# A change to a kernel

A Trainium2 kernel in Tile. Each change is traced through the code before it is run; then its result is given, and at the end why.

## The inputs

From the reference program:

~~~python
D_MODEL = 1024
BATCH = 1
SEQ = 512
DEPTH = 1
CHUNK = 64
Q_BLOCK = 128
D_FF = 2816
FFN_RES_WEIGHT = 0.5
ADA_SUBLAYERS = 3
ADA_WIDTH = ADA_SUBLAYERS * 3 * D_MODEL
MLA_HEADS = 8
MLA_Q_RANK = 256
MLA_KV_RANK = 128
MLA_NOPE = 64
MLA_ROPE = 32
MLA_V = 64
ROPE_THETA = 10000.0
CA_HEADS = 8
CA_HEAD_DIM = 64
CA_LEFT_CHUNKS = 8
CA_BAND = CA_LEFT_CHUNKS + 1
MAX_REL_DIST = 256
CA_WIDTH = CA_HEADS * CA_HEAD_DIM
MLA_OUT_WIDTH = MLA_HEADS * MLA_V
W_IN_COLS = MLA_Q_RANK + MLA_KV_RANK + MLA_ROPE + 3 * CA_WIDTH + 2 * D_MODEL
EPS = 1e-6
NEG_INF = -1e30
kernel_name = "hybrid_mla_chunkattn_macaron_adaln"
_drawn_inputs = setup_inputs
def setup_inputs(seed: int = 0) -> dict:
    key = jax.random.key(seed)
    ks = jax.random.split(key, 24)
    L, D = DEPTH, D_MODEL
    def w(k, shape, fan_in, mult=1.0):
        return jax.random.normal(k, shape, jnp.float32) * (mult * fan_in ** -0.5)
    def gain(k, shape):
        return 1.0 + 0.1 * jax.random.normal(k, shape, jnp.float32)
    offsets = jax.random.randint(ks[2], (BATCH, 1), 0, 64, dtype=jnp.int32) * CHUNK
    positions = offsets + jnp.arange(SEQ, dtype=jnp.int32)[None, :]
    return {
        "x": jax.random.normal(ks[0], (BATCH, SEQ, D), jnp.float32),
        "c": jax.random.normal(ks[1], (BATCH, D), jnp.float32),
        "positions": positions,
        "w_ada": w(ks[3], (L, D, ADA_WIDTH), D),
        "b_ada": 0.1 * jax.random.normal(ks[4], (L, ADA_WIDTH), jnp.float32),
        "ffn1_norm": gain(ks[5], (L, D)),
        "ffn1_w_in": w(ks[6], (L, D, 2 * D_FF), D),
        "ffn1_w_out": w(ks[7], (L, D_FF, D), D_FF),
        "mix_norm": gain(ks[8], (L, D)),
        "w_in": w(ks[9], (L, D, W_IN_COLS), D),
        "mla_q_norm": gain(ks[10], (L, MLA_Q_RANK)),
        "mla_w_uq": w(ks[11], (L, MLA_Q_RANK, MLA_HEADS * (MLA_NOPE + MLA_ROPE)), MLA_Q_RANK),
        "mla_kv_norm": gain(ks[12], (L, MLA_KV_RANK)),
        "mla_w_ukv": w(ks[13], (L, MLA_KV_RANK, MLA_HEADS * (MLA_NOPE + MLA_V)), MLA_KV_RANK),
        "rel_bias": 0.5 * jax.random.normal(ks[14], (L, 2 * MAX_REL_DIST + 1, CA_HEADS), jnp.float32),
        "w_branch_a": w(ks[15], (L, MLA_OUT_WIDTH, D), MLA_OUT_WIDTH),
        "w_branch_b": w(ks[16], (L, CA_WIDTH, D), CA_WIDTH),
        "w_out": w(ks[17], (L, D, D), D),
        "ffn2_norm": gain(ks[18], (L, D)),
        "ffn2_w_in": w(ks[19], (L, D, 2 * D_FF), D),
        "ffn2_w_out": w(ks[20], (L, D_FF, D), D_FF),
        "final_norm": gain(ks[21], (D,)),
    }
def setup_inputs(seed=0):
    import zlib
    import numpy as np
    out = dict(_drawn_inputs(seed))
    spreads = {}
    factors = {'mix_norm': 2.803, 'mla_q_norm': 8.0, 'mla_kv_norm': 3.27}
    for name, (base, spread) in spreads.items():
        noise = np.random.default_rng([zlib.crc32(name.encode()), seed]).standard_normal(out[name].shape)
        drawn = base * np.exp(spread * noise) if base else spread * noise
        out[name] = __import__('jax').numpy.asarray(drawn.astype(out[name].dtype))
    for name, factor in factors.items():
        out[name] = (out[name] * factor).astype(out[name].dtype)
    return out
~~~

## The kernel

This version passes the check below. Parts that the changes do not touch are left out, as marked.

~~~python
import math
from contextlib import ExitStack
import numpy as np
import concourse.bass as bass
import concourse.tile as tile
from concourse import mybir
from concourse.masks import make_identity
F32 = mybir.dt.float32
F32R = mybir.dt.float32r
I32 = mybir.dt.int32
AF = mybir.ActivationFunctionType
ALU = mybir.AluOpType
AX = mybir.AxisListType
PSUM = bass.MemoryType.PSUM
P = 128
S = 512
D = 1024
NT = S // P
KT = D // P
FF = 2816
NF = FF // P
F0 = 3
HEADS = 8
NOPE, ROPE = 64, 32
QD = NOPE + ROPE
HROPE = ROPE // 2
LAT = 256 + 128 + 32
EPS = 1e-6
BIG = 1e30
MLA_SCALE = QD ** -0.5
CA_SCALE = 64 ** -0.5
COL_FFN1, COL_MIX, COL_FFN2, COL_Q, COL_KV, COL_C = 0, 8, 16, 24, 26, 27
NCOL = 35
def split_bits(value, bits, parts):
    out = []
    for _ in range(parts - 1):
        _, e = math.frexp(value)
        q = 2.0 ** (e - bits)
        piece = math.floor(value / q) * q
        out.append(piece)
        value -= piece
    out.append(float(np.float32(value)))
    return out
class Block:
    def __init__(self, tc, io, ctx):
        self.tc, self.nc, self.io = tc, tc.nc, io
        nc = self.nc
        self.fix = ctx.enter_context(tc.tile_pool(name="fix", bufs=1))
        self.ring = ctx.enter_context(tc.tile_pool(name="ring", bufs=3))
        self.ps = ctx.enter_context(tc.tile_pool(name="ps", bufs=2, space=PSUM))
        fix = self.fix
        self.x = fix.tile([P, NT, D], F32, tag="x16", name="x_sb")
        dram = ctx.enter_context(tc.tile_pool(name="dram", bufs=1, space=bass.MemoryType.DRAM))
        self.x_home = [dram.tile([P, D], F32, name=f"x_home{t}") for t in range(NT)]
        self.hH = fix.tile([P, KT, S], F32R, name="h_hi")
        self.hL = fix.tile([P, KT, S], F32R, name="h_lo")
        self.ident = fix.tile([P, P], F32, name="ident")
        self.ones = fix.tile([P, P], F32R, name="ones")
        self.cols = fix.tile([P, NCOL], F32, name="cols_sb")
        self.cact = fix.tile([P, KT], F32, name="cact")
        self.neghalf = fix.tile([P, 4], F32, name="neghalf")
        self.scale = [fix.tile([P, KT], F32, name=f"scale{i}") for i in range(3)]
        self.shift = [fix.tile([P, KT], F32, name=f"shift{i}") for i in range(3)]
        self.cos = fix.tile([P, NT, HROPE], F32, name="cos_sb")
        self.sin = fix.tile([P, NT, HROPE], F32, name="sin_sb")
        self.ss = fix.tile([P, NT, 2], F32, name="ss")
        self.rstd = fix.tile([P, NT], F32, name="rstd")
        make_identity(nc, self.ident)
        nc.gpsimd.memset(self.ones.bitcast(F32), 1.0)
        nc.gpsimd.memset(self.neghalf, -0.5)
    def bank(self, tag):
        return self.ps.tile([P, 512], F32, tag=tag, name="ps_" + tag, bufs={"mm": 3, "o": 1}.get(tag, 2))
    def sc4(self, shape=(P, D), dtype=F32):
        return self.ring.tile(list(shape), dtype, tag="sc4", name="sc4")
    def raw(self, n, src):
        t = self.ring.tile([P, n], F32, tag="raw", name="raw", bufs=4)
        self.nc.sync.dma_start(t, src)
        return t
    def split(self, src, hi, lo, low_engine=None):
        nc = self.nc
        nc.scalar.copy(hi, src)
        (low_engine or nc.vector).tensor_tensor(lo, src, hi.bitcast(F32), op=ALU.subtract)
    def unit(self, n, src, low_engine=None):
        raw = self.raw(n, src)
        hi = self.ring.tile([P, n], F32R, tag="wh", name="wh")
        lo = self.ring.tile([P, n], F32R, tag="wl", name="wl")
        self.split(raw, hi, lo, low_engine or self.low_engine)
        return hi, lo
    def mm3(self, ps, lhs, rhs, start, stop):
        (lh, ll), (rh, rl) = lhs, rhs
        mm = self.nc.tensor.matmul
        mm(ps, lh, rh, start=start, stop=False)
        mm(ps, lh, rl, start=False, stop=False)
        mm(ps, ll, rh, start=False, stop=stop)
    def rsqrt(self, out, mean):
        nc = self.nc
        n = mean.shape[-1]
        nc.gpsimd.tensor_tensor(out, mean, self.neghalf[:, :n], op=ALU.pow)
    def square_half(self, t, hf, junk):
        self.nc.scalar.activation(
            junk, self.x[:, t, hf * 512:(hf + 1) * 512], AF.Square,
            scale=1.0 / 32.0, accum_out=self.ss[:, t, hf:hf + 1])
    def token_rstd(self, t):
        nc = self.nc
        nc.vector.tensor_scalar(self.ss[:, t, 0:1], self.ss[:, t, 0:1], EPS, None, op0=ALU.add)
        nc.vector.tensor_tensor(self.ss[:, t, 0:1], self.ss[:, t, 0:1], self.ss[:, t, 1:2], op=ALU.add)
        self.rsqrt(self.rstd[:, t:t + 1], self.ss[:, t, 0:1])
    def norm_token(self, t, which, xn):
# ... lines 109 to 122 left out
        ts = slice(t * P, (t + 1) * P)
        self.split(h32, self.hH[:, :, ts], self.hL[:, :, ts])
    def ada_init(self, acc, n, src):
        self.nc.gpsimd.memset(acc[:, :n], 0.0)
        self.nc.scalar.dma_start(acc[0:1, :n], src)
    def ada_step(self, acc, j, w):
        self.nc.vector.scalar_tensor_tensor(acc, w, self.cact[:, j:j + 1], acc, op0=ALU.mult, op1=ALU.add)
    def ada_columns(self, acc, n, tag="t"):
        nc = self.nc
        res = self.ring.tile([P, KT], F32, tag="adac", name="adac", bufs=2)
        for g in range(0, n, 4):
            m = min(4, n - g)
            pt = self.bank(tag)
            for j in range(m):
                nc.tensor.transpose(pt[:, j * P:(j + 1) * P], acc[:, (g + j) * P:(g + j + 1) * P], self.ident)
            nc.vector.tensor_reduce(
                res[:, g:g + m], pt[:, :m * P].rearrange("p (j c) -> p j c", j=m), axis=AX.X, op=ALU.add)
        return res
    def ada_rows(self, acc, out):
        nc = self.nc
        hi, lo = self.sc4(dtype=F32R), self.sc4(dtype=F32R)
        self.split(acc, hi, lo)
        for hf in range(2):
            cs = slice(hf * 512, (hf + 1) * 512)
            ps = self.bank("t")
            nc.tensor.matmul(ps, self.ones, hi[:, cs], start=True, stop=False)
            nc.tensor.matmul(ps, self.ones, lo[:, cs], start=False, stop=True)
            nc.scalar.mul(out[:, cs], ps, 0.5)
    def ada_vector(self, pool, vec):
        io = self.io
        acc = pool.tile([P, D], F32, tag="ada", name="ada_acc")
# ... lines 154 to 157 left out
        layer, kind = divmod(vec, 3)
        if kind == 2:
            self.gate[layer] = self.fix.tile([P, D], F32, tag="gate", name="gate_bc", bufs=2)
# ... lines 161 to 168 left out
    def vectors(self, pool, vecs):
        for vec in vecs:
            yield from self.ada_vector(pool, vec)
    @staticmethod
    def advance(gen, n):
        for _ in range(n):
            next(gen, None)
    def set_scale(self, layer, ks, res):
        col = (COL_FFN1, COL_MIX, COL_FFN2)[layer]
        self.nc.vector.scalar_tensor_tensor(
            self.scale[layer][:, ks], res, 1.0, self.cols[:, col + ks.start:col + ks.stop],
            op0=ALU.add, op1=ALU.mult)
    def rope_angles(self):
        nc, io = self.nc, self.io
        n = NT * HROPE
        work = self.sc4((P, 4, n))
        pos_i = self.ring.tile([P, NT], I32, tag="posi", name="pos_i", bufs=1)
# ... lines 186 to 203 left out
        sin = self.sin.rearrange("p t f -> p (t f)")
        cos = self.cos.rearrange("p t f -> p (t f)")
        nc.scalar.activation(sin, ang, AF.Sin)
        nc.scalar.activation(q, ang, AF.Sin, scale=0.5)
        nc.vector.tensor_tensor(q, q, q, op=ALU.mult)
        nc.vector.tensor_scalar(cos, q, -2.0, 1.0, op0=ALU.mult, op1=ALU.add)
    def start(self, pool):
        nc, io = self.nc, self.io
        nc.scalar.dma_start(self.cols, io["cols"])
        xns = []
        for t in range(NT):
            nc.sync.dma_start(self.x[:, t], io["x"][t * P:(t + 1) * P])
            xn = pool.tile([P, D], F32, tag="act", name="xn0", bufs=NF)
# ... lines 217 to 223 left out
        for k in range(KT):
            acc = pool.tile([P, D], F32, tag="act", name="ada0", bufs=NF)
# ... lines 226 to 244 left out
    def swiglu(self, pool, psg, psu):
        nc = self.nc
        sc = self.sc4((P, 2, S))
        nc.scalar.activation(sc[:, 0], psg, AF.Silu)
        nc.vector.tensor_tensor(sc[:, 1], sc[:, 0], psu, op=ALU.mult)
        act = pool.tile([P, 2, S], F32R, tag="act", name="act", bufs=NF)
        self.split(sc[:, 1], act[:, 0], act[:, 1])
        return act
    def ffn_up(self, pool, w1, fs, side, early=0):
        jobs = [(f, gu) for f in fs for gu in range(2)]
        ps, units, acts = {}, {}, []
        def mms(job, ns):
            hi, lo = units[job]
            for k in range(KT):
                cs = slice(k * P, (k + 1) * P)
                self.mm3(ps[job][:, ns], (hi[:, cs], lo[:, cs]), (self.hH[:, k, ns], self.hL[:, k, ns]),
                         k == 0, k == KT - 1)
# ... lines 262 to 277 left out
        return acts
    def down(self, lhs, nk, w2, gate, tail, after):
        nc = self.nc
        nu = nk // 2
        def mms(u, unit, t, ps):
            hi, lo = unit
            for j in range(2):
                k = 2 * u + j
                cs = slice(j * 512, (j + 1) * 512)
                self.mm3(ps[t], lhs(k, t), (hi[:, cs], lo[:, cs]), k == 0, k == nk - 1)
        for hf in range(2):
            cs = slice(hf * 512, (hf + 1) * 512)
            ps = [self.bank(tag) for tag in (("mm", "mm", "mm", "o") if hf else ("s", "s", "t", "t"))]
            held = []
            for u in range(nu):
                unit = self.unit(D, w2[hf][:, 2 * u:2 * u + 2])
                if u < nu - tail:
                    for t in range(NT):
                        mms(u, unit, t, ps)
                else:
                    held.append((u, unit))
            for t in range(NT):
                for u, unit in held:
                    mms(u, unit, t, ps)
                y32 = self.sc4()
                y = y32[:, cs]
                nc.vector.tensor_tensor(y, ps[t], gate[:, cs], op=ALU.mult)
                nc.vector.tensor_tensor(self.x[:, t, cs], self.x[:, t, cs], y, op=ALU.add)
                self.square_half(t, hf, y)
                if hf:
                    self.token_rstd(t)
                    after(t, y32)
    def v_parts(self, mp, v, h):
        nc = self.nc
        vs = mp.tile([P, NT, P], F32R, tag="vs", name="vs", bufs=2)
        o = (h % 2) * 64
        src = v[:, :, h * 64:(h + 1) * 64]
        hi, lo = vs[:, :, o:o + 64], vs[:, :, 64 - o:128 - o]
        nc.scalar.copy(hi, src)
        nc.gpsimd.tensor_tensor(lo, src, hi.bitcast(F32), op=ALU.subtract)
        return vs
    def attend(self, mp, h, scores, mask, v, out):
        nc = self.nc
        probs = self.sc4((P, 10 * P))
        st = mp.tile([P, 16], F32, tag="stat", name="stat", bufs=3)
        offs = []
        for qi in range(NT):
            n = (qi + 1) * P
            o = P * (qi * (qi + 1) // 2)
            offs.append(o)
            s = self.bank("s")
            scores(s, qi, n)
            p = probs[:, o:o + n]
            low, tot, inv = (st[:, 4 * qi + i:4 * qi + i + 1] for i in range(3))
            nc.vector.tensor_tensor_reduce(
                p, s[:, :n], mask[:, (NT - 1 - qi) * P:], 1.0, 3.0e38, ALU.add, ALU.min, low)
            nc.scalar.activation(p, p, AF.Exp, scale=-1.0, bias=low, accum_out=tot)
            nc.vector.reciprocal(inv, tot)
            nc.vector.tensor_scalar(p, p, inv, None, op0=ALU.mult)
        vs = self.v_parts(mp, v, h)
        o = self.bank("o")
        for kb in range(NT):
            n = (NT - kb) * P
            pt = self.bank("t")
            for i, qi in enumerate(range(kb, NT)):
                nc.tensor.transpose(
                    pt[:, i * P:(i + 1) * P], probs[:, offs[qi] + kb * P:offs[qi] + (kb + 1) * P], self.ident)
            ph = mp.tile([P, 512], F32R, tag="pt_hi", name="pt_hi", bufs=2)
            pl = mp.tile([P, 512], F32R, tag="pt_lo", name="pt_lo", bufs=2)
            nc.scalar.copy(ph[:, :n], pt[:, :n])
            nc.vector.tensor_tensor(pl[:, :n], pt[:, :n], ph[:, :n].bitcast(F32), op=ALU.subtract)
            nc.tensor.matmul(o[:, kb * P:], vs[:, kb], ph[:, :n], start=kb == 0, stop=False)
            nc.tensor.matmul(o[:, kb * P:], vs[:, kb], pl[:, :n], start=False, stop=kb == NT - 1)
        if h % 2 == 0:
            self.o32 = mp.tile([P, 512], F32, tag="o32", name="o32", bufs=2)
        b = (h % 2) * 64
        main, rest = slice(b, b + 64), slice(64 - b, 128 - b)
        nc.scalar.copy(self.o32[main], o[rest])
        nc.vector.tensor_tensor(self.o32[main], o[main], self.o32[main], op=ALU.add)
        if h % 2:
            self.split(self.o32, out[0][:, h // 2], out[1][:, h // 2])
    def project(self, ps, src):
        hi, lo = self.unit(D, src)
        for k in range(KT):
            cs = slice(k * P, (k + 1) * P)
            self.mm3(ps, (hi[:, cs], lo[:, cs]), (self.hH[:, k], self.hL[:, k]), k == 0, k == KT - 1)
    def latents(self, mp, t, wlat, lat_hi, lat_lo, kpe):
        nc = self.nc
        ts = slice(t * P, (t + 1) * P)
        ps = self.bank("s")
        for k in range(KT):
            self.mm3(ps[:, :LAT], (self.hH[:, k, ts], self.hL[:, k, ts]), (wlat[k // 4][0][:, k % 4], wlat[k // 4][1][:, k % 4]),
                     k == 0, k == KT - 1)
        st = mp.tile([P, 16], F32, tag="stat", name="stat", bufs=3)
        lat = self.sc4((P, 2, 384))
        nc.scalar.activation(lat[:, 0, :256], ps[:, :256], AF.Square, scale=1.0 / 16.0, accum_out=st[:, 0:1])
        nc.scalar.activation(lat[:, 0, 256:], ps[:, 256:384], AF.Square, accum_out=st[:, 1:2])
        nc.vector.tensor_scalar(st[:, 1:2], st[:, 1:2], 1.0 / 128.0, None, op0=ALU.mult)
        nc.vector.tensor_scalar(st[:, 0:2], st[:, 0:2], EPS, None, op0=ALU.add)
        self.rsqrt(st[:, 2:4], st[:, 0:2])
        nc.vector.tensor_scalar(lat[:, 0, :256], ps[:, :256], st[:, 2:3], None, op0=ALU.mult)
        nc.vector.tensor_scalar(lat[:, 0, 256:], ps[:, 256:384], st[:, 3:4], None, op0=ALU.mult)
        nc.scalar.copy(kpe[:, t], ps[:, 384:LAT])
        pt = self.bank("mm")
        for j in range(3):
            js = slice(j * P, (j + 1) * P)
            nc.tensor.transpose(pt[:, js], lat[:, 0, js], self.ident)
            nc.scalar.mul(lat[:, 1, js], pt[:, js], self.cols[:, COL_Q + j:COL_Q + j + 1])
        self.split(lat[:, 1].rearrange("p (j c) -> p j c", j=3), lat_hi[:, :, ts], lat_lo[:, :, ts])
    def rotate(self, mp, v, cos, sin, shape):
        x1, x2 = v
        rot = mp.tile([P, 4] + shape, F32, tag="rot", name="rot", bufs=1)
        a, b, c, d = (rot[:, i] for i in range(4))
        tt = self.nc.gpsimd.tensor_tensor
        tt(a, x1, cos, op=ALU.mult)
        tt(b, x2, sin, op=ALU.mult)
        tt(c, x1, sin, op=ALU.mult)
        tt(d, x2, cos, op=ALU.mult)
        tt(x1, a, b, op=ALU.subtract)
        tt(x2, c, d, op=ALU.add)
    def x6(self, shape, dtype, name):
        return self.mp.tile(shape, dtype, tag="x6", name=name, bufs=4)
    def x8(self, shape, dtype, name):
        return self.mp.tile(shape, dtype, tag="x8", name=name, bufs=5)
    def mla_inputs(self, wlat):
        nc, io, mp = self.nc, self.io, self.mp
        lat_hi, lat_lo = (self.x6([P, 3, S], F32R, "lat_" + p) for p in "hl")
        kpe = mp.tile([P, NT, ROPE], F32, name="kpe")
        for t in range(NT):
            nc.scalar.dma_start(self.x_home[t], self.x[:, t])
            self.latents(mp, t, wlat, lat_hi, lat_lo, kpe)
        for t in range(NT):
            self.rotate(mp, (kpe[:, t, :HROPE], kpe[:, t, HROPE:]), self.cos[:, t], self.sin[:, t], [HROPE])
        q_tok = [self.x6([P, 2, 768], F32, "q_tok") for _ in range(2)]
        k_tok = self.x8([P, NT, 512], F32, "k_tok")
        v_a = mp.tile([P, NT, 512], F32, tag="v", name="v_a", bufs=1)
        wq = [self.unit(768, io["w_uq"][:, k]) for k in range(2)]
        for t in range(NT):
            ts = slice(t * P, (t + 1) * P)
            q = q_tok[t // 2][:, t % 2]
            for g in range(2):
                ps = self.bank("mm")
                gs = slice(g * 384, (g + 1) * 384)
                for k in range(2):
                    self.mm3(ps[:, :384], (lat_hi[:, k, ts], lat_lo[:, k, ts]), (wq[k][0][:, gs], wq[k][1][:, gs]),
                             k == 0, k == 1)
                nc.scalar.mul(q[:, gs], ps[:, :384], -MLA_SCALE)
            v = q.rearrange("p (h d) -> p h d", h=HEADS)
            cos = self.cos[:, t].unsqueeze(1).to_broadcast([P, HEADS, HROPE])
            sin = self.sin[:, t].unsqueeze(1).to_broadcast([P, HEADS, HROPE])
            self.rotate(mp, (v[:, :, NOPE:NOPE + HROPE], v[:, :, NOPE + HROPE:]), cos, sin, [HEADS, HROPE])
        wkv = self.unit(D, io["w_ukv"])
        for t in range(NT):
            ts = slice(t * P, (t + 1) * P)
            for g, dst in enumerate((k_tok, v_a)):
                ps = self.bank("mm")
                gs = slice(g * 512, (g + 1) * 512)
                self.mm3(ps, (lat_hi[:, 2, ts], lat_lo[:, 2, ts]), (wkv[0][:, gs], wkv[1][:, gs]), True, True)
                nc.scalar.copy(dst[:, t], ps)
        return q_tok, k_tok, kpe, v_a
    def ca_pair(self, pr):
        nc, io = self.nc, self.io
        pair = [self.x6([P, 3, S], F32R, f"ca_{i}") for i in range(2)]
        for kind in range(2):
            ps = self.bank("mm")
            self.project(ps, io["w_ca"][kind, pr])
            for i, st in enumerate(pair):
                m, o = slice(i * 64, i * 64 + 64), slice(64 - i * 64, 128 - i * 64)
                if kind == 0:
                    nc.scalar.mul(st[m, 0], ps[m], -CA_SCALE)
                    nc.vector.scalar_tensor_tensor(
                        st[o, 0], ps[m], -CA_SCALE, st[m, 0].bitcast(F32), op0=ALU.mult, op1=ALU.subtract)
                else:
                    nc.scalar.copy(st[m, 1], ps[m])
                    nc.scalar.copy(st[o, 1], ps[m])
                    nc.vector.tensor_tensor(st[m, 2], ps[m], st[m, 1].bitcast(F32), op=ALU.subtract)
                    nc.vector.tensor_tensor(st[o, 2], ps[m], st[m, 1].bitcast(F32), op=ALU.subtract)
        return pair
    def branch(self, o, src):
        unit = None
        for m in range(KT):
            if m % 2 == 0:
                unit = self.unit(D, src[:, m:m + 2])
            ps = self.bank("mm")
            for k in range(4):
                cs = slice((m % 2) * 512 + k * P, (m % 2) * 512 + (k + 1) * P)
                self.mm3(ps, (unit[0][:, cs], unit[1][:, cs]), (o[0][:, k], o[1][:, k]), k == 0, k == 3)
            yield m, ps
    def mix(self, after):
        nc, io, mp = self.nc, self.io, self.mp
        wlat = []
        for u in range(2):
            hi, lo = (self.x8([P, 4, LAT], F32R, f"wlat_{p}") for p in "hl")
            for j in range(2):
                js = slice(2 * j, 2 * j + 2)
                raw = self.raw(2 * LAT, io["w_lat"][:, 4 * u + 2 * j:4 * u + 2 * j + 2])
                self.split(raw.rearrange("p (k c) -> p k c", k=2), hi[:, js], lo[:, js])
            wlat.append((hi, lo))
        self.low_engine = nc.gpsimd
        q_tok, k_tok, kpe, v_a = self.mla_inputs(wlat)
        gate = self.fix.tile([P, KT, S], F32, tag="x16", name="gate_a")
        zmask = mp.tile([P, 512], F32, tag="mask", name="zmask", bufs=2)
        nc.gpsimd.memset(zmask, 0.0)
        nc.gpsimd.memset(zmask[:64, 448:], BIG)
        kT = self.x8([P, 2, 2, S], F32R, "kT")
        qTs = self.x8([P, 2, 2, S], F32R, "qT")
        pk = self.bank("t")
        for t in range(NT):
            nc.tensor.transpose(pk[:ROPE, t * P:(t + 1) * P], kpe[:, t], self.ident)
        for i in range(2):
            nc.scalar.copy(kT[NOPE:QD, i, 0], pk[:ROPE])
            nc.vector.tensor_tensor(kT[NOPE:QD, i, 1], pk[:ROPE], kT[NOPE:QD, i, 0].bitcast(F32), op=ALU.subtract)
        o_a = [self.x8([P, 4, S], F32R, "o_a" + p) for p in "hl"]
        for h in range(HEADS):
            kh, kl = kT[:, h % 2, 0], kT[:, h % 2, 1]
            qh, ql = qTs[:QD, h % 2, 0], qTs[:QD, h % 2, 1]
            pq, pk = self.bank("t"), self.bank("t")
            for t in range(NT):
                ts = slice(t * P, (t + 1) * P)
                nc.tensor.transpose(pq[:QD, ts], q_tok[t // 2][:, t % 2, h * QD:(h + 1) * QD], self.ident)
                nc.tensor.transpose(pk[:NOPE, ts], k_tok[:, t, h * NOPE:(h + 1) * NOPE], self.ident)
            nc.scalar.copy(qh, pq[:QD])
            nc.vector.tensor_tensor(ql, pq[:QD], qh.bitcast(F32), op=ALU.subtract)
            nc.scalar.copy(kh[:NOPE], pk[:NOPE])
            nc.vector.tensor_tensor(kl[:NOPE], pk[:NOPE], kh[:NOPE].bitcast(F32), op=ALU.subtract)
            def scores(s, qi, n):
                qs = slice(qi * P, (qi + 1) * P)
                self.mm3(s[:, :n], (qh[:, qs], ql[:, qs]), (kh[:QD, :n], kl[:QD, :n]), True, True)
            self.attend(mp, h, scores, zmask, v_a, o_a)
        pairs = [self.ca_pair(0)]
        for m in range(KT):
            ps = self.bank("mm")
            self.project(ps, io["w_gate"][0, m])
            nc.scalar.activation(gate[:, m], ps, AF.Tanh, scale=0.5)
        v_b = mp.tile([P, NT, 512], F32, tag="v", name="v_b", bufs=1)
        for c in range(2):
            units = [self.unit(D, io["w_cav"][c][:, 4 * u:4 * u + 4]) for u in range(2)]
            for t in range(NT):
                ts = slice(t * P, (t + 1) * P)
                ps = self.bank("mm")
                for k in range(KT):
                    hi, lo = units[k // 4]
                    cs = slice(k % 4 * 256, (k % 4 + 1) * 256)
                    self.mm3(ps[:, :256], (self.hH[:, k, ts], self.hL[:, k, ts]), (hi[:, cs], lo[:, cs]), k == 0, k == KT - 1)
                nc.scalar.copy(v_b[:, t, c * 256:(c + 1) * 256], ps[:, :256])
        pairs.append(self.ca_pair(1))
        o_b = [self.x8([P, 4, S], F32R, "o_b" + p) for p in "hl"]
        for h in range(HEADS):
            if h % 2 == 0 and h // 2 > 1:
                pairs.append(self.ca_pair(h // 2))
            st = pairs[h // 2][h % 2]
            bias = mp.tile([P, 512], F32, tag="mask", name="bias", bufs=2)
            nc.scalar.dma_start(bias, io["rel"][h])
            nc.gpsimd.tensor_scalar(bias, bias, -1.0, 0.0, op0=ALU.mult, op1=ALU.add)
            nc.gpsimd.memset(bias[:64, 448:], BIG)
            def scores(s, qi, n):
                qs = slice(qi * P, (qi + 1) * P)
                nc.tensor.matmul(s[:, :n], st[:, 0, qs], st[:, 1, :n], start=True, stop=False)
                nc.tensor.matmul(s[:, :n], st[:, 0, qs], st[:, 2, :n], start=False, stop=True)
            self.attend(mp, h, scores, bias, v_b, o_b)
        for m, ps in self.branch(o_a, io["w_br_a"]):
            nc.vector.scalar_tensor_tensor(gate[:, m], gate[:, m], 1.0, ps, op0=ALU.add, op1=ALU.mult)
        merged = []
        for i in range(3):
            new = self.x6 if i < 2 else self.x8
            merged.append([new([P, 3, S], F32R, "merged_" + p) for p in "hl"])
        for m, ps in self.branch(o_b, io["w_br_b"]):
            pg = self.bank("mm")
            self.project(pg, io["w_gate"][1, m])
            tb = self.sc4((P, 2, 512))
            nc.scalar.activation(tb[:, 0], pg, AF.Tanh, scale=0.5)
            nc.vector.scalar_tensor_tensor(tb[:, 1], tb[:, 0], 1.0, ps, op0=ALU.add, op1=ALU.mult)
            nc.gpsimd.tensor_tensor(tb[:, 0], tb[:, 1], gate[:, m], op=ALU.add)
            self.split(tb[:, 0], merged[m // 3][0][:, m % 3], merged[m // 3][1][:, m % 3])
        self.low_engine = nc.vector
        self.x = self.fix.tile([P, NT, D], F32, tag="x16", name="x_back")
        for t in range(NT):
            nc.scalar.dma_start(self.x[:, t], self.x_home[t])
        def lhs(k, t):
            ts = slice(t * P, (t + 1) * P)
            return merged[k // 3][0][:, k % 3, ts], merged[k // 3][1][:, k % 3, ts]
        self.down(lhs, KT, io["w_out"], self.gate[1], 2, after)
    def build(self):
        nc, io, tc = self.nc, self.io, self.tc
        self.gate = {}
        self.low_engine = nc.vector
        with tc.tile_pool(name="ffn1", bufs=1) as fp:
            banks = self.start(fp)
            acts = [self.swiglu(fp, banks[2 * i], banks[2 * i + 1]) for i in range(F0)]
            self.rope_angles()
            gen = self.vectors(fp, (2, 4, 3, 5, 7, 6))
            acts = acts + self.ffn_up(fp, io["w1a"], range(F0, NF), lambda f: self.advance(gen, 3))
            self.advance(gen, 99)
            def lhs(k, t):
                ts = slice(t * P, (t + 1) * P)
                return acts[k][:, 0, ts], acts[k][:, 1, ts]
            self.down(lhs, NF, io["w2a"], self.gate[0], 3, lambda t, xn: self.norm_token(t, 1, xn))
        with tc.tile_pool(name="mix", bufs=1, reuse_waits="tile") as mp:
            self.mp = mp
            self.mix(lambda t, xn: self.norm_token(t, 2, xn))
        with tc.tile_pool(name="ffn2", bufs=1, reuse_waits="tile") as fp:
            fin = self.fix.tile([P, D], F32, tag="gate", name="final_gain", bufs=2)
            nc.scalar.dma_start(fin, io["final"].to_broadcast([P, D]))
            def finish(t, o32):
                for hf in range(2):
                    cs = slice(hf * 512, (hf + 1) * 512)
                    o = o32[:, cs]
                    nc.vector.scalar_tensor_tensor(
                        o, self.x[:, t, cs], self.rstd[:, t:t + 1], fin[:, cs], op0=ALU.mult, op1=ALU.mult)
                    nc.sync.dma_start(io["out"][t * P:(t + 1) * P, cs], o)
            gen2 = self.vectors(fp, (8,))
            acts2 = self.ffn_up(fp, io["w1b"], range(NF), lambda f: self.advance(gen2, f >= 4), early=3)
            self.advance(gen2, 99)
            def lhs2(k, t):
                ts = slice(t * P, (t + 1) * P)
                return acts2[k][:, 0, ts], acts2[k][:, 1, ts]
            self.down(lhs2, NF, io["w2b"], self.gate[2], 3, finish)
def emit(tc, io):
    with ExitStack() as ctx:
        Block(tc, io, ctx).build()
# ... lines 598 to 624 left out
    out["w_ca"] = c(np.stack([tiles(w[:, LAT:LAT + 512]), tiles(w[:, LAT + 512:LAT + 1024])]))
    out["w_cav"] = c(kmaj(w[:, LAT + 1024:LAT + 1536]).reshape(P, KT, 2, 256).transpose(2, 0, 1, 3))
    g0 = LAT + 1536
    out["w_gate"] = c(np.stack([tiles(w[:, g0:g0 + D]), tiles(w[:, g0 + D:g0 + 2 * D])]))
# ... lines 629 to 639 left out
FREQ = (
# ... lines 641 to 644 left out
def kernel(**inputs):
# ... lines 646 to 649 left out
    io = {}
    for name, v in arrays.items():
        io[name] = nc.dram_tensor(name, v.shape, mybir.dt.from_np(v.dtype), kind="ExternalInput").ap()
    io["out"] = nc.dram_tensor("out", (S, D), F32, kind="ExternalOutput").ap()
# ... lines 654 to 658 left out
~~~

## The check

Each version is built for the chip and then run in the instruction-level simulator with its race detector on. The run must end, and the outputs must be finite and agree with the reference within bounds. A version can fail by a data race, a semaphore race, a deadlock, NaN or inf, wrong values, a read of memory that it has not written, or a refusal by the build. The simulator fills memory that was never written with NaN and refuses most reads of bytes that still belong to an earlier tile. Tile gives a tile its slot at its first write; tiles of one tag take their slots in the order in which the code first writes them, while other ready work may be reordered; a deadlock over slots is found when the kernel is built.

## Change 1, to the kernel above

~~~diff
--- before.py
+++ after.py
@@ -41,6 +41,81 @@
         value -= piece
     out.append(float(np.float32(value)))
     return out
+class Head:
+    def __init__(self, blk, h, scores, mask, v, out):
+        self.blk, self.nc, self.h, self.scores_into, self.mask, self.out = blk, blk.nc, h, scores, mask, out
+        mp = blk.mp
+        self.probs = blk.sc4((P, 10 * P))
+        self.st = mp.tile([P, 16], F32, tag="stat", name="stat", bufs=3)
+        self.vs = blk.v_parts(mp, v, h)
+        self.offs = [P * (qi * (qi + 1) // 2) for qi in range(NT)]
+        self.pts = {}
+    def scores(self, qi):
+        nc = self.nc
+        n, o = (qi + 1) * P, self.offs[qi]
+        s = self.blk.bank("s")
+        self.scores_into(s, qi, n)
+        p = self.probs[:, o:o + n]
+        low, tot, inv = (self.st[:, 4 * qi + i:4 * qi + i + 1] for i in range(3))
+        nc.vector.tensor_tensor_reduce(
+            p, s[:, :n], self.mask[:, (NT - 1 - qi) * P:], 1.0, 3.0e38, ALU.add, ALU.min, low)
+        nc.scalar.activation(p, p, AF.Exp, scale=-1.0, bias=low, accum_out=tot)
+        nc.vector.reciprocal(inv, tot)
+        nc.vector.tensor_scalar(p, p, inv, None, op0=ALU.mult)
+    def turn(self, kb):
+        nc, mp = self.nc, self.blk.mp
+        n = (NT - kb) * P
+        pt = self.blk.bank("t")
+        for i, qi in enumerate(range(kb, NT)):
+            o = self.offs[qi] + kb * P
+            nc.tensor.transpose(pt[:, i * P:(i + 1) * P], self.probs[:, o:o + P], self.blk.ident)
+        ph = mp.tile([P, 512], F32R, tag="pt_hi", name="pt_hi", bufs=2)
+        pl = mp.tile([P, 512], F32R, tag="pt_lo", name="pt_lo", bufs=2)
+        nc.scalar.copy(ph[:, :n], pt[:, :n])
+        nc.vector.tensor_tensor(pl[:, :n], pt[:, :n], ph[:, :n].bitcast(F32), op=ALU.subtract)
+        self.pts[kb] = ph, pl
+    def values(self, kb):
+        mm = self.nc.tensor.matmul
+        if kb == 0:
+            self.o = self.blk.bank("o")
+        n = (NT - kb) * P
+        for i, part in enumerate(self.pts[kb]):
+            mm(self.o[:, kb * P:], self.vs[:, kb], part[:, :n], start=kb == 0 and i == 0, stop=kb == NT - 1 and i == 1)
+    def finish(self):
+        nc, blk, h = self.nc, self.blk, self.h
+        if h % 2 == 0:
+            blk.o32 = blk.mp.tile([P, 512], F32, tag="o32", name="o32", bufs=2)
+        o32, b = blk.o32, (h % 2) * 64
+        main, rest = slice(b, b + 64), slice(64 - b, 128 - b)
+        nc.scalar.copy(o32[main], self.o[rest])
+        nc.vector.tensor_tensor(o32[main], self.o[main], o32[main], op=ALU.add)
+        if h % 2:
+            blk.split(o32, self.out[0][:, h // 2], self.out[1][:, h // 2])
+class Fill:
+    def __init__(self, ahead):
+        self.jobs, self.ready, self.run, self.ahead = [], [], None, ahead
+    def add(self, prepare, run):
+        self.jobs.append((prepare, run))
+    def look(self, n):
+        while self.jobs and len(self.ready) < n:
+            prepare, run = self.jobs.pop(0)
+            self.ready.append((run, prepare()))
+    def __call__(self, n):
+        while n > 0:
+            if self.run is None:
+                self.look(1)
+                if not self.ready:
+                    return
+                run, units = self.ready.pop(0)
+                self.run = run(units)
+                self.look(self.ahead)
+            try:
+                next(self.run)
+                n -= 1
+            except StopIteration:
+                self.run = None
+    def drain(self):
+        self(1 << 30)
 class Block:
     def __init__(self, tc, io, ctx):
         self.tc, self.nc, self.io = tc, tc.nc, io
@@ -316,52 +391,31 @@
         nc.scalar.copy(hi, src)
         nc.gpsimd.tensor_tensor(lo, src, hi.bitcast(F32), op=ALU.subtract)
         return vs
-    def attend(self, mp, h, scores, mask, v, out):
-        nc = self.nc
-        probs = self.sc4((P, 10 * P))
-        st = mp.tile([P, 16], F32, tag="stat", name="stat", bufs=3)
-        offs = []
-        for qi in range(NT):
-            n = (qi + 1) * P
-            o = P * (qi * (qi + 1) // 2)
-            offs.append(o)
-            s = self.bank("s")
-            scores(s, qi, n)
-            p = probs[:, o:o + n]
-            low, tot, inv = (st[:, 4 * qi + i:4 * qi + i + 1] for i in range(3))
-            nc.vector.tensor_tensor_reduce(
-                p, s[:, :n], mask[:, (NT - 1 - qi) * P:], 1.0, 3.0e38, ALU.add, ALU.min, low)
-            nc.scalar.activation(p, p, AF.Exp, scale=-1.0, bias=low, accum_out=tot)
-            nc.vector.reciprocal(inv, tot)
-            nc.vector.tensor_scalar(p, p, inv, None, op0=ALU.mult)
-        vs = self.v_parts(mp, v, h)
-        o = self.bank("o")
-        for kb in range(NT):
-            n = (NT - kb) * P
-            pt = self.bank("t")
-            for i, qi in enumerate(range(kb, NT)):
-                nc.tensor.transpose(
-                    pt[:, i * P:(i + 1) * P], probs[:, offs[qi] + kb * P:offs[qi] + (kb + 1) * P], self.ident)
-            ph = mp.tile([P, 512], F32R, tag="pt_hi", name="pt_hi", bufs=2)
-            pl = mp.tile([P, 512], F32R, tag="pt_lo", name="pt_lo", bufs=2)
-            nc.scalar.copy(ph[:, :n], pt[:, :n])
-            nc.vector.tensor_tensor(pl[:, :n], pt[:, :n], ph[:, :n].bitcast(F32), op=ALU.subtract)
-            nc.tensor.matmul(o[:, kb * P:], vs[:, kb], ph[:, :n], start=kb == 0, stop=False)
-            nc.tensor.matmul(o[:, kb * P:], vs[:, kb], pl[:, :n], start=False, stop=kb == NT - 1)
-        if h % 2 == 0:
-            self.o32 = mp.tile([P, 512], F32, tag="o32", name="o32", bufs=2)
-        b = (h % 2) * 64
-        main, rest = slice(b, b + 64), slice(64 - b, 128 - b)
-        nc.scalar.copy(self.o32[main], o[rest])
-        nc.vector.tensor_tensor(self.o32[main], o[main], self.o32[main], op=ALU.add)
-        if h % 2:
-            self.split(self.o32, out[0][:, h // 2], out[1][:, h // 2])
-    def project(self, ps, src):
-        hi, lo = self.unit(D, src)
-        for k in range(KT):
-            cs = slice(k * P, (k + 1) * P)
-            self.mm3(ps, (hi[:, cs], lo[:, cs]), (self.hH[:, k], self.hL[:, k]), k == 0, k == KT - 1)
-    def latents(self, mp, t, wlat, lat_hi, lat_lo, kpe):
+    def projection(self, src, evacuate):
+        def run(unit):
+            hi, lo = unit
+            ps = self.bank("mm")
+            for k in range(KT):
+                cs = slice(k * P, (k + 1) * P)
+                self.mm3(ps, (hi[:, cs], lo[:, cs]), (self.hH[:, k], self.hL[:, k]), k == 0, k == KT - 1)
+                if k == KT - 1:
+                    evacuate(ps)
+                yield
+        self.fill.add(lambda: self.unit(D, src), run)
+    def branch(self, o, src, evacuate):
+        def run(unit, m0):
+            hi, lo = unit
+            for m in (m0, m0 + 1):
+                ps = self.bank("mm")
+                for k in range(4):
+                    cs = slice((m - m0) * 512 + k * P, (m - m0) * 512 + (k + 1) * P)
+                    self.mm3(ps, (hi[:, cs], lo[:, cs]), (o[0][:, k], o[1][:, k]), k == 0, k == 3)
+                    if k == 3:
+                        evacuate(m, ps)
+                    yield
+        return [(lambda m0=m0: self.unit(D, src[:, m0:m0 + 2]), lambda unit, m0=m0: run(unit, m0)) for m0 in range(0, KT, 2)]
+    def latents(self, t, wlat, lat_hi, lat_lo, kpe):
+        mp = self.mp
         nc = self.nc
         ts = slice(t * P, (t + 1) * P)
         ps = self.bank("s")
@@ -378,6 +432,7 @@
         nc.vector.tensor_scalar(lat[:, 0, :256], ps[:, :256], st[:, 2:3], None, op0=ALU.mult)
         nc.vector.tensor_scalar(lat[:, 0, 256:], ps[:, 256:384], st[:, 3:4], None, op0=ALU.mult)
         nc.scalar.copy(kpe[:, t], ps[:, 384:LAT])
+        yield
         pt = self.bank("mm")
         for j in range(3):
             js = slice(j * P, (j + 1) * P)
@@ -400,19 +455,21 @@
     def x8(self, shape, dtype, name):
         return self.mp.tile(shape, dtype, tag="x8", name=name, bufs=5)
     def mla_inputs(self, wlat):
-        nc, io, mp = self.nc, self.io, self.mp
+        nc, io, mp, fill = self.nc, self.io, self.mp, self.fill
         lat_hi, lat_lo = (self.x6([P, 3, S], F32R, "lat_" + p) for p in "hl")
         kpe = mp.tile([P, NT, ROPE], F32, name="kpe")
-        for t in range(NT):
-            nc.scalar.dma_start(self.x_home[t], self.x[:, t])
-            self.latents(mp, t, wlat, lat_hi, lat_lo, kpe)
-        for t in range(NT):
-            self.rotate(mp, (kpe[:, t, :HROPE], kpe[:, t, HROPE:]), self.cos[:, t], self.sin[:, t], [HROPE])
         q_tok = [self.x6([P, 2, 768], F32, "q_tok") for _ in range(2)]
         k_tok = self.x8([P, NT, 512], F32, "k_tok")
         v_a = mp.tile([P, NT, 512], F32, tag="v", name="v_a", bufs=1)
-        wq = [self.unit(768, io["w_uq"][:, k]) for k in range(2)]
-        for t in range(NT):
+        wq, wkv = [], []
+        def load():
+            wq.extend(self.unit(768, io["w_uq"][:, k]) for k in range(2))
+            raw = self.raw(D, io["w_ukv"])
+            for g in range(2):
+                parts = [mp.tile([P, 512], F32R, tag=tag, name="wkv", bufs=2) for tag in ("pt_hi", "pt_lo")]
+                self.split(raw[:, g * 512:(g + 1) * 512], *parts, self.low_engine)
+                wkv.append(parts)
+        def queries(t):
             ts = slice(t * P, (t + 1) * P)
             q = q_tok[t // 2][:, t % 2]
             for g in range(2):
@@ -426,22 +483,47 @@
             cos = self.cos[:, t].unsqueeze(1).to_broadcast([P, HEADS, HROPE])
             sin = self.sin[:, t].unsqueeze(1).to_broadcast([P, HEADS, HROPE])
             self.rotate(mp, (v[:, :, NOPE:NOPE + HROPE], v[:, :, NOPE + HROPE:]), cos, sin, [HEADS, HROPE])
-        wkv = self.unit(D, io["w_ukv"])
-        for t in range(NT):
+        def keys_values(t):
             ts = slice(t * P, (t + 1) * P)
             for g, dst in enumerate((k_tok, v_a)):
                 ps = self.bank("mm")
-                gs = slice(g * 512, (g + 1) * 512)
-                self.mm3(ps, (lat_hi[:, 2, ts], lat_lo[:, 2, ts]), (wkv[0][:, gs], wkv[1][:, gs]), True, True)
+                self.mm3(ps, (lat_hi[:, 2, ts], lat_lo[:, 2, ts]), wkv[g], True, True)
                 nc.scalar.copy(dst[:, t], ps)
+        parts = []
+        for t in range(NT):
+            nc.scalar.dma_start(self.x_home[t], self.x[:, t])
+            parts.append(self.latents(t, wlat, lat_hi, lat_lo, kpe))
+        first = lambda t: next(parts[t])
+        def second(t):
+            next(parts[t], None)
+            self.rotate(mp, (kpe[:, t, :HROPE], kpe[:, t, HROPE:]), self.cos[:, t], self.sin[:, t], [HROPE])
+        first(0)
+        first(1)
+        load()
+        second(0)
+        first(2)
+        second(1)
+        queries(0)
+        keys_values(0)
+        first(3)
+        second(2)
+        queries(1)
+        keys_values(1)
+        fill(3)
+        second(3)
+        queries(2)
+        keys_values(2)
+        fill(4)
+        queries(3)
+        keys_values(3)
         return q_tok, k_tok, kpe, v_a
     def ca_pair(self, pr):
         nc, io = self.nc, self.io
-        pair = [self.x6([P, 3, S], F32R, f"ca_{i}") for i in range(2)]
-        for kind in range(2):
-            ps = self.bank("mm")
-            self.project(ps, io["w_ca"][kind, pr])
-            for i, st in enumerate(pair):
+        pair = []
+        def evacuate(kind, ps):
+            if not pair:
+                pair.extend(self.x6([P, 3, S], F32R, f"ca_{i}") for i in range(2))
+            for i, st in enumerate(pair[:2]):
                 m, o = slice(i * 64, i * 64 + 64), slice(64 - i * 64, 128 - i * 64)
                 if kind == 0:
                     nc.scalar.mul(st[m, 0], ps[m], -CA_SCALE)
@@ -452,17 +534,55 @@
                     nc.scalar.copy(st[o, 1], ps[m])
                     nc.vector.tensor_tensor(st[m, 2], ps[m], st[m, 1].bitcast(F32), op=ALU.subtract)
                     nc.vector.tensor_tensor(st[o, 2], ps[m], st[m, 1].bitcast(F32), op=ALU.subtract)
+            if kind:
+                pair.append(None)
+        for kind in range(2):
+            self.projection(io["w_ca"][kind, pr], lambda ps, kind=kind: evacuate(kind, ps))
         return pair
-    def branch(self, o, src):
-        unit = None
-        for m in range(KT):
-            if m % 2 == 0:
-                unit = self.unit(D, src[:, m:m + 2])
-            ps = self.bank("mm")
-            for k in range(4):
-                cs = slice((m % 2) * 512 + k * P, (m % 2) * 512 + (k + 1) * P)
-                self.mm3(ps, (unit[0][:, cs], unit[1][:, cs]), (o[0][:, k], o[1][:, k]), k == 0, k == 3)
-            yield m, ps
+    def ca_values(self, v_b):
+        nc, io = self.nc, self.io
+        def run(units, c):
+            for t in range(NT):
+                ts = slice(t * P, (t + 1) * P)
+                ps = self.bank("mm")
+                for k in range(KT):
+                    hi, lo = units[k // 4]
+                    cs = slice(k % 4 * 256, (k % 4 + 1) * 256)
+                    self.mm3(ps[:, :256], (self.hH[:, k, ts], self.hL[:, k, ts]), (hi[:, cs], lo[:, cs]), k == 0, k == KT - 1)
+                    if k == KT - 1:
+                        nc.scalar.copy(v_b[:, t, c * 256:(c + 1) * 256], ps[:, :256])
+                    yield
+        for c in range(2):
+            self.fill.add(lambda c=c: [self.unit(D, io["w_cav"][c][:, 4 * u:4 * u + 4]) for u in range(2)],
+                          lambda units, c=c: run(units, c))
+    def cycle(self, cur, nxt, steps):
+        fill = self.fill
+        if nxt:
+            nxt = nxt()
+        fill(steps[0])
+        cur.turn(0)
+        fill(steps[1])
+        cur.turn(1)
+        if nxt:
+            nxt.scores(0)
+            nxt.scores(1)
+        fill(steps[2])
+        cur.values(0)
+        if nxt:
+            nxt.scores(2)
+        fill(steps[3])
+        cur.turn(2)
+        cur.values(1)
+        fill(steps[4])
+        if nxt:
+            nxt.scores(3)
+        cur.turn(3)
+        fill(steps[5])
+        cur.values(2)
+        cur.values(3)
+        cur.finish()
+        fill(steps[6])
+        return nxt
     def mix(self, after):
         nc, io, mp = self.nc, self.io, self.mp
         wlat = []
@@ -474,8 +594,28 @@
                 self.split(raw.rearrange("p (k c) -> p k c", k=2), hi[:, js], lo[:, js])
             wlat.append((hi, lo))
         self.low_engine = nc.gpsimd
+        fill = self.fill = Fill(2)
+        with self.tc.manual_schedule(engines={mybir.EngineType.PE}):
+            merged = self.attention(wlat)
+        self.low_engine = nc.vector
+        self.x = self.fix.tile([P, NT, D], F32, tag="x16", name="x_back")
+        for t in range(NT):
+            nc.scalar.dma_start(self.x[:, t], self.x_home[t])
+        def lhs(k, t):
+            ts = slice(t * P, (t + 1) * P)
+            return merged[k // 3][0][:, k % 3, ts], merged[k // 3][1][:, k % 3, ts]
+        self.down(lhs, KT, io["w_out"], self.gate[1], 2, after)
+    def attention(self, wlat):
+        nc, io, mp, fill = self.nc, self.io, self.mp, self.fill
+        gate = []
+        def gate_a(m, ps):
+            if not gate:
+                gate.append(self.fix.tile([P, KT, S], F32, tag="x16", name="gate_a"))
+            nc.scalar.activation(gate[0][:, m], ps, AF.Tanh, scale=0.5)
+        pairs = [self.ca_pair(0)]
+        for m in range(KT):
+            self.projection(io["w_gate"][0, m], lambda ps, m=m: gate_a(m, ps))
         q_tok, k_tok, kpe, v_a = self.mla_inputs(wlat)
-        gate = self.fix.tile([P, KT, S], F32, tag="x16", name="gate_a")
         zmask = mp.tile([P, 512], F32, tag="mask", name="zmask", bufs=2)
         nc.gpsimd.memset(zmask, 0.0)
         nc.gpsimd.memset(zmask[:64, 448:], BIG)
@@ -488,13 +628,15 @@
             nc.scalar.copy(kT[NOPE:QD, i, 0], pk[:ROPE])
             nc.vector.tensor_tensor(kT[NOPE:QD, i, 1], pk[:ROPE], kT[NOPE:QD, i, 0].bitcast(F32), op=ALU.subtract)
         o_a = [self.x8([P, 4, S], F32R, "o_a" + p) for p in "hl"]
-        for h in range(HEADS):
+        def mla_head(h):
             kh, kl = kT[:, h % 2, 0], kT[:, h % 2, 1]
             qh, ql = qTs[:QD, h % 2, 0], qTs[:QD, h % 2, 1]
             pq, pk = self.bank("t"), self.bank("t")
             for t in range(NT):
                 ts = slice(t * P, (t + 1) * P)
                 nc.tensor.transpose(pq[:QD, ts], q_tok[t // 2][:, t % 2, h * QD:(h + 1) * QD], self.ident)
+            for t in range(NT):
+                ts = slice(t * P, (t + 1) * P)
                 nc.tensor.transpose(pk[:NOPE, ts], k_tok[:, t, h * NOPE:(h + 1) * NOPE], self.ident)
             nc.scalar.copy(qh, pq[:QD])
             nc.vector.tensor_tensor(ql, pq[:QD], qh.bitcast(F32), op=ALU.subtract)
@@ -503,28 +645,10 @@
             def scores(s, qi, n):
                 qs = slice(qi * P, (qi + 1) * P)
                 self.mm3(s[:, :n], (qh[:, qs], ql[:, qs]), (kh[:QD, :n], kl[:QD, :n]), True, True)
-            self.attend(mp, h, scores, zmask, v_a, o_a)
-        pairs = [self.ca_pair(0)]
-        for m in range(KT):
-            ps = self.bank("mm")
-            self.project(ps, io["w_gate"][0, m])
-            nc.scalar.activation(gate[:, m], ps, AF.Tanh, scale=0.5)
-        v_b = mp.tile([P, NT, 512], F32, tag="v", name="v_b", bufs=1)
-        for c in range(2):
-            units = [self.unit(D, io["w_cav"][c][:, 4 * u:4 * u + 4]) for u in range(2)]
-            for t in range(NT):
-                ts = slice(t * P, (t + 1) * P)
-                ps = self.bank("mm")
-                for k in range(KT):
-                    hi, lo = units[k // 4]
-                    cs = slice(k % 4 * 256, (k % 4 + 1) * 256)
-                    self.mm3(ps[:, :256], (self.hH[:, k, ts], self.hL[:, k, ts]), (hi[:, cs], lo[:, cs]), k == 0, k == KT - 1)
-                nc.scalar.copy(v_b[:, t, c * 256:(c + 1) * 256], ps[:, :256])
-        pairs.append(self.ca_pair(1))
-        o_b = [self.x8([P, 4, S], F32R, "o_b" + p) for p in "hl"]
-        for h in range(HEADS):
-            if h % 2 == 0 and h // 2 > 1:
-                pairs.append(self.ca_pair(h // 2))
+            return Head(self, h, scores, zmask, v_a, o_a)
+        def ca_head(h):
+            while len(pairs[h // 2]) < 3:
+                fill(1)
             st = pairs[h // 2][h % 2]
             bias = mp.tile([P, 512], F32, tag="mask", name="bias", bufs=2)
             nc.scalar.dma_start(bias, io["rel"][h])
@@ -534,29 +658,50 @@
                 qs = slice(qi * P, (qi + 1) * P)
                 nc.tensor.matmul(s[:, :n], st[:, 0, qs], st[:, 1, :n], start=True, stop=False)
                 nc.tensor.matmul(s[:, :n], st[:, 0, qs], st[:, 2, :n], start=False, stop=True)
-            self.attend(mp, h, scores, bias, v_b, o_b)
-        for m, ps in self.branch(o_a, io["w_br_a"]):
-            nc.vector.scalar_tensor_tensor(gate[:, m], gate[:, m], 1.0, ps, op0=ALU.add, op1=ALU.mult)
+            return Head(self, h, scores, bias, v_b, o_b)
+        cur = mla_head(0)
+        fill(5)
+        for qi in range(NT):
+            cur.scores(qi)
+            fill(1)
+        for h in range(1, HEADS):
+            cur = self.cycle(cur, lambda: mla_head(h), (2, 2, 1, 1, 2, 1, 1))
+        v_b = mp.tile([P, NT, 512], F32, tag="v", name="v_b", bufs=1)
+        o_b = [self.x8([P, 4, S], F32R, "o_b" + p) for p in "hl"]
+        self.ca_values(v_b)
+        pairs.append(self.ca_pair(1))
+        def gated_a(m, ps):
+            nc.vector.scalar_tensor_tensor(gate[0][:, m], gate[0][:, m], 1.0, ps, op0=ALU.add, op1=ALU.mult)
+        ya = self.branch(o_a, io["w_br_a"], gated_a)
+        fill.jobs += ya[:2]
+        pairs.append(self.ca_pair(2))
+        fill.jobs += ya[2:]
+        pairs.append(self.ca_pair(3))
+        cur = self.cycle(cur, lambda: ca_head(0), (3, 3, 4, 4, 6, 6, 6))
+        fill(32)
+        for h in range(1, HEADS):
+            cur = self.cycle(cur, lambda: ca_head(h), (1, 1, 2, 2, 1, 2, 1))
         merged = []
         for i in range(3):
             new = self.x6 if i < 2 else self.x8
             merged.append([new([P, 3, S], F32R, "merged_" + p) for p in "hl"])
-        for m, ps in self.branch(o_b, io["w_br_b"]):
-            pg = self.bank("mm")
-            self.project(pg, io["w_gate"][1, m])
-            tb = self.sc4((P, 2, 512))
-            nc.scalar.activation(tb[:, 0], pg, AF.Tanh, scale=0.5)
+        tbs = {}
+        def gate_b(m, ps):
+            tbs[m] = self.sc4((P, 2, 512))
+            nc.scalar.activation(tbs[m][:, 0], ps, AF.Tanh, scale=0.5)
+        def merge(m, ps):
+            tb = tbs.pop(m)
             nc.vector.scalar_tensor_tensor(tb[:, 1], tb[:, 0], 1.0, ps, op0=ALU.add, op1=ALU.mult)
-            nc.gpsimd.tensor_tensor(tb[:, 0], tb[:, 1], gate[:, m], op=ALU.add)
+            nc.gpsimd.tensor_tensor(tb[:, 0], tb[:, 1], gate[0][:, m], op=ALU.add)
             self.split(tb[:, 0], merged[m // 3][0][:, m % 3], merged[m // 3][1][:, m % 3])
-        self.low_engine = nc.vector
-        self.x = self.fix.tile([P, NT, D], F32, tag="x16", name="x_back")
-        for t in range(NT):
-            nc.scalar.dma_start(self.x[:, t], self.x_home[t])
-        def lhs(k, t):
-            ts = slice(t * P, (t + 1) * P)
-            return merged[k // 3][0][:, k % 3, ts], merged[k // 3][1][:, k % 3, ts]
-        self.down(lhs, KT, io["w_out"], self.gate[1], 2, after)
+        yb = self.branch(o_b, io["w_br_b"], merge)
+        for m in range(KT):
+            self.projection(io["w_gate"][1, m], lambda ps, m=m: gate_b(m, ps))
+            if m % 2:
+                fill.jobs.append(yb[m // 2])
+        self.cycle(cur, None, (3, 2, 2, 2, 2, 2, 0))
+        fill.drain()
+        return merged
     def build(self):
         nc, io, tc = self.nc, self.io, self.tc
         self.gate = {}
~~~

### Trace

1. The diff, hunk by hunk.
- New class `Head`: the old `attend` is split into `scores`, `turn`, `values` and `finish`. It touches tags `sc4`, `stat`, `vs`, `pt_hi`, `pt_lo`, `o32` and banks `s`, `t`, `o`. Its constructor calls `blk.v_parts(mp, v, h)`.
- New class `Fill`: a queue of (prepare, run) jobs. It touches `raw`, `wh`, `wl` and bank `mm`.
- `attend` and `project` go; `projection` and a queued `branch` come, using bank `mm`.
- `latents` becomes a generator with one `yield` before its `mm` bank.
- `mla_inputs`: `load`, `queries` and `keys_values` are interleaved by token tile, and `wkv` moves from `wh`/`wl` to `pt_hi`/`pt_lo`.
- `ca_pair` and `ca_values` are deferred through the queue, touching `x6` and `v_b`.
- `cycle` overlaps two heads. `mix`/`attention` run it under a manual PE order, and `gate_a`, `v_b`, `o_b`, the pairs, `tbs` and `merged` move.

2. `Fill`, by hand. `add` only appends to `self.jobs`. The first call does `look(1)`, pops the job, makes the generator, then prepares up to `ahead` = 2 more. Each `next` costs one step. A projection gives 8 steps, with `evacuate(ps)` called inside step 8 before its `yield`. Nothing of a job runs before a `fill(...)` call reaches it.

3. Latents. Does `first(t)` leave `lat` live in too many slots? `lat` comes from `sc4` with 3 slots. At `first(2)`, `second(0)` has already been issued, so tiles 1 and 2 are live. At `first(3)`, `second(1)` has been issued, so 2 and 3 are. Two of three slots suffice. `kpe[:, t]` is written in the first half and rotated in `second(t)`, before the `pk` transposes.

4. `wkv`: two halves of [P, 512] F32R in each of `pt_hi` and `pt_lo`, both `bufs=2`, so both slots of each tag are taken. The next writers of these tags are in `turn(0)` of MLA head 0, issued after `keys_values(3)`, the last reader. `mm3(ps, ..., wkv[g], True, True)` receives the [hi, lo] list and unpacks it. This holds.

5. Can lookahead deadlock `wh`/`wl` (3 slots)? `wq` holds two. `fill(3)` prepares ca kind 0 in the third, then asks for two more (ca kind 1 and gate 0). Those wait for `wq`, whose last readers are in `queries(3)`. The PE work before that point reads only `wq` and the ca kind 0 unit, and only PE has its order pinned, so the blocked ACT copies do not stop other ready ACT work. No cycle.

6. Bank `mm`, 3 slots: the partly accumulated projection holds one across `second(3)` and the `queries` calls, and the other two rotate. The PSUM page of the Trainium skill says a start-flagged matmul clears bits in its own 2 KiB bank only. Each `ps` tile is a whole bank, so the open sum survives.

7. `x6`, 4 slots: lat_h, lat_l and two `q_tok`. Fill steps are 3 + 4 = 7 by the end of `mla_inputs`, so the evacuation at step 8 falls in `fill(5)`, after the last readers of `lat_*` in `keys_values(3)`. Pair 0 then takes those slots. Steps reach 7 + 5 + 4 = 16, so both kinds of pair 0 are done and `pair.append(None)` makes its length 3.

8. MLA cycles: 2+2+1+1+2+1+1 = 10 steps, times 7 = 70, against 8 projections x 8 = 64. The queue empties and `if not self.ready: return` ends the call. `gate_a` is therefore complete before CA work starts. `x16` has one slot, and its `x` readers include the `x_home` DMAs issued earlier, so Tile can order the reuse.

9. `vs` (2 slots): cur and nxt, with head h-1 finished before head h+1 is constructed. `v_a` is fully written by `keys_values(3)` before `mla_head(0)` constructs a `Head`. So for MLA the early `v_parts` call in the constructor is fed.

10. The same question for CA: who writes `v_b` before its first reader? In order, the code does:
`v_b = mp.tile([P, NT, 512], F32, tag="v", name="v_b", bufs=1)`, which writes nothing;
`self.ca_values(v_b)`, which only calls `self.fill.add` twice;
pair 1, `ya`, pair 2 and pair 3, all queue appends;
`cur = self.cycle(cur, lambda: ca_head(0), (3, 3, 4, 4, 6, 6, 6))`.
Inside `cycle` the first action is `nxt = nxt()`, before `fill(steps[0])`.

11. Could `ca_head(0)` drain the queue itself? It has `while len(pairs[h // 2]) < 3: fill(1)`. By step 7, `len(pairs[0])` is already 3, so the loop makes no trip. It then builds the bias and returns `Head(self, 0, scores, bias, v_b, o_b)`. The constructor runs `self.vs = blk.v_parts(mp, v, h)`, which issues `nc.scalar.copy(hi, src)` with `src = v_b[:, :, 0:64]`, then the gpsimd subtract from the same `src`.

12. The only writer is `nc.scalar.copy(v_b[:, t, c * 256:(c + 1) * 256], ps[:, :256])` at k = 7 of each t. For c = 0, t = 0 that is queue step 8. The fills after construction are 3, 3, 4 and so on, so step 8 lies in `fill(steps[2])`. The writer for t = 3, c = 0 is step 32, the end of this cycle. All 128 columns x 4 tiles are complete only after `fill(32)` brings the count to 64. So head 0's read of `v_b` precedes every write in program order.

13. Can dependency tracking rescue it? Tracking follows the traced order. The later copies become writes after that read, never producers of it. `v_b` has no slot yet either, since a slot comes at the first write. The single `v` slot last held `v_a`. The read therefore meets either never-written bytes or another tile's bytes, on every schedule.

14. Remaining places. After 64 steps: pair 1 to 16, `ya[:2]` to 32, pair 2 to 48 (first evacuation at 40), `ya[2:]` to 64, pair 3 to 80 (first evacuation at 72). The h = 1 cycle gives 10; `ca_head(2)` forces 16; h = 2 and h = 3 reach 36; `ca_head(4)` forces 48. Pair 0's last scores are in the h = 1 cycle, before step 40. Pair 1's last are in h = 3, before step 72. No slot cycle in `x6`.

15. Final drain: `tbs` needs two `sc4` slots (m, m+1) beside head 7's `probs`, three in all, and `merge` frees both before `gate_b(m + 2)`. In `x8`, the two `o_b` tiles take two of the three slots of `k_tok`, `kT`, `qT`; `merged[2]` takes the third and an `o_a` slot, free after queue step 64. No cycle here.

16. Weighing. Slots, banks and step counts for the interleaving hold where printed. One certain fault remains: CA head 0 splits `v_b` in the `Head` constructor before any queued job has written it. It occurs in the traced order, independent of timing, so a read of an unwritten tile is the forecast. NaN propagation or a slot wait would be only other appearances of the same read.

Verdict before the run: it reads memory that it has not written, or goes out of bounds (chance of passing: 3 in 100).

### Result

The version read memory that it had not written, or went out of bounds.

~~~text
RuntimeError: Attempt to read data for sbuf tensor v_b_4402 (id: 554) accessed memory that's potentially conflicting with
  - v_a_2985 (line 463, 
~~~

## Trying a fix

Steps 10 to 13 found this fault. The message's `v_b_4402` (id 554) is the unwritten source in `v_parts`; `v_a_2985`, whose line 463 is its `mp.tile` line, is the earlier tile of tag `v`. The message is cut after that. `turn(0)` fits both tiles' lifetimes.

~~~diff
--- before.py
+++ after.py
@@ -48,5 +48,5 @@
         self.probs = blk.sc4((P, 10 * P))
         self.st = mp.tile([P, 16], F32, tag="stat", name="stat", bufs=3)
-        self.vs = blk.v_parts(mp, v, h)
+        self.v = v
         self.offs = [P * (qi * (qi + 1) // 2) for qi in range(NT)]
         self.pts = {}
@@ -65,4 +65,6 @@
     def turn(self, kb):
         nc, mp = self.nc, self.blk.mp
+        if kb == 0:
+            self.vs = self.blk.v_parts(mp, self.v, self.h)
         n = (NT - kb) * P
         pt = self.blk.bank("t")
~~~

CA head 0 now reads `v_b` after `fill(32)`, when 32 + 32 = 64 steps have written it. MLA head 7 reads `v_a` after 3 steps, before the first `v_b` write at step 8; delaying to `values(0)` would come after 10 steps and lock the single slot. `vs` needs no extra slot. The remaining risk is a later fault in the pinned PE order that this read hid, though the printed counts show none. Chance of passing: 87 in 100.

The patched version passed the check.

The run confirms that `v_parts` in `turn(0)` closes the fault; the patched version was not run on a chip. The patch cures it and keeps the overlap of heads. "lock the single slot" is false of `values(0)`: the `v_b` copy would wait there for `v_a`, but only PE is pinned, steps 9 and 10 have another `mm` bank, and the copies in `v_parts` could still run. The code shows no other place to mend.

## Why change 1 failed

The rule, that a read must follow the write of its bytes, comes from the check; the order comes from the code. The old `attend` also called `v_parts`, but only after the `v_b` loops had been written out in full. A chip would be harmed (not run): the code gives head 0 no computed CA values to split, whatever bytes lie there.

The trace in hindsight. Steps 10 to 12 decided it: `nxt = nxt()` runs before any job that writes `v_b`, and step 11 shows that the `while` loop makes no trip.

Step 12 is false in "All 128 columns x 4 tiles are complete only after `fill(32)`". `v_b` has 512 columns per tile. Head 0 reads columns 0:64, written by c = 0 and complete at step 32, before `fill(32)`; all 512 are complete at step 64.

Step 15 is false in "three in all". The last cycle fills 3+2+2+2+2+2+0 = 13 steps, and `gate_b(1)` comes at step 16, in `drain`. So head 7's `probs` stands beside `tbs[0]` only: two slots.

The message settles step 13's alternative: another tile's bytes. The patched version leaves the interleaving of steps 3 to 8 and 14 unchanged, and it passed. It moves the early `v_parts` call that step 9 describes into `turn(0)`, for the MLA heads too.

To carry over. When straight-line code becomes queued jobs, check for each constructor or early call that reads a tile whether the fills before it have reached the step that writes those bytes; adding a job writes nothing.
